# A change to a kernel

A Trainium2 kernel in raw Bass. Each change is traced through the code before it is run; then its result is given, and at the end why.

## The inputs

From the reference program:

~~~python
D_MODEL = 1024
BATCH = 1
SEQ = 128
DEPTH = 2
DEC_BATCH = 1
DEC_SEQ = 256
PAST_LEN = 128
GRID_W = 64
EPS = 1e-6
NEG_BIG = -1e30
ATTN_QBLK = 128
A_HEADS = 4
A_DIM = 32
ROPE_BASE = 10000.0
B_HEADS = 4
B_DK = 64
B_DV = 64
B_CHUNK = 32
C_HEADS = 4
C_DIM = 64
NA_WIN_H = 8
NA_WIN_W = 16
NA_QW = 16
NA_KW = NA_QW + NA_WIN_W
D_GROUPS = 4
D_GROUP_DIM = 64
A_W = A_HEADS * 2 * A_DIM
B_KW = B_HEADS * B_DK
B_VW = B_HEADS * B_DV
C_W = C_HEADS * C_DIM
D_W = D_GROUPS * D_GROUP_DIM
MIX_W = A_W + B_VW + C_W + D_W
PROJ_SPLITS = (A_W, A_W, A_W, B_KW, B_KW, B_KW, B_VW, B_VW, C_W, C_W, C_W, D_W)
PROJ_W = 3 * A_W + 3 * B_KW + 2 * B_VW + 3 * C_W + D_W
N_EXPERTS = 16
N_GROUPS = 4
TOP_K = 2
D_EXPERT = 512
kernel_name = "hybrid_dit_prefix_step"
_drawn_inputs = setup_inputs
def setup_inputs(seed: int = 0) -> dict:
    key = jax.random.key(seed)
    ks = jax.random.split(key, 26)
    f32 = jnp.float32
    nrm = lambda k, shape, s: jax.random.normal(k, shape, f32) * s
    return {
        "x_prompt": nrm(ks[0], (BATCH, SEQ, D_MODEL), 1.0),
        "x_sample": nrm(ks[1], (DEC_BATCH, DEC_SEQ, D_MODEL), 1.0),
        "cache_diff_k": nrm(ks[2], (DEC_BATCH, DEPTH, A_HEADS, PAST_LEN, 2 * A_DIM), 1.0),
        "cache_diff_v": nrm(ks[3], (DEC_BATCH, DEPTH, A_HEADS, PAST_LEN, 2 * A_DIM), 1.0),
        "cache_na_k": nrm(ks[4], (DEC_BATCH, DEPTH, C_HEADS, PAST_LEN, C_DIM), 1.0),
        "cache_na_v": nrm(ks[5], (DEC_BATCH, DEPTH, C_HEADS, PAST_LEN, C_DIM), 1.0),
        "state_hgrn": nrm(ks[6], (DEC_BATCH, DEPTH, 2, B_HEADS, B_DK, B_DV), 0.5),
        "c": nrm(ks[7], (DEC_BATCH, D_MODEL), 1.0),
        "c_ctx": nrm(ks[8], (D_MODEL,), 1.0),
        "norm1_g": 1.0 + nrm(ks[9], (DEPTH, D_MODEL), 0.05),
        "norm2_g": 1.0 + nrm(ks[10], (DEPTH, D_MODEL), 0.05),
        "ada_w": nrm(ks[11], (DEPTH, D_MODEL, 6 * D_MODEL), 0.5 * D_MODEL ** -0.5),
        "ada_b": nrm(ks[12], (DEPTH, 6 * D_MODEL), 0.02),
        "w_in": nrm(ks[13], (DEPTH, D_MODEL, PROJ_W), D_MODEL ** -0.5),
        "w_out": nrm(ks[14], (DEPTH, MIX_W, D_MODEL), MIX_W ** -0.5),
        "diff_lambda": nrm(ks[15], (DEPTH, 4, A_DIM), 0.1),
        "diff_subln_g": 1.0 + nrm(ks[16], (DEPTH, 2 * A_DIM), 0.05),
        "hgrn_lb_logits": nrm(ks[17], (DEPTH, 2, B_KW), 0.5),
        "hgrn_norm_g": 1.0 + nrm(ks[18], (DEPTH, B_DV), 0.05),
        "na_rpb": nrm(ks[19], (DEPTH, C_HEADS, 2 * NA_WIN_H - 1, 2 * NA_WIN_W - 1), 0.5),
        "router_w": nrm(ks[20], (D_MODEL, N_EXPERTS), D_MODEL ** -0.5),
        "router_b": nrm(ks[21], (N_EXPERTS,), 0.01),
        "moe_w_gate": nrm(ks[22], (DEPTH, N_EXPERTS, D_MODEL, D_EXPERT), D_MODEL ** -0.5),
        "moe_w_up": nrm(ks[23], (DEPTH, N_EXPERTS, D_MODEL, D_EXPERT), D_MODEL ** -0.5),
        "moe_w_down": nrm(ks[24], (DEPTH, N_EXPERTS, D_EXPERT, D_MODEL), D_EXPERT ** -0.5),
        "final_norm_g": 1.0 + nrm(ks[25], (D_MODEL,), 0.05),
    }
def setup_inputs(seed=0):
    import zlib
    import numpy as np
    out = dict(_drawn_inputs(seed))
    spreads = {}
    factors = {'state_hgrn': 8.0, 'hgrn_norm_g': 4.049}
    for name, (base, spread) in spreads.items():
        noise = np.random.default_rng([zlib.crc32(name.encode()), seed]).standard_normal(out[name].shape)
        drawn = base * np.exp(spread * noise) if base else spread * noise
        out[name] = __import__('jax').numpy.asarray(drawn.astype(out[name].dtype))
    for name, factor in factors.items():
        out[name] = (out[name] * factor).astype(out[name].dtype)
    return out
~~~

## The kernel

This version passes the check below. Parts that the changes do not touch are left out, as marked.

~~~python
import math
from contextlib import ExitStack
import numpy as np
import concourse.bass as bass
from concourse import mybir
F32 = mybir.dt.float32
U32 = mybir.dt.uint32
ALU = mybir.AluOpType
ACT = mybir.ActivationFunctionType
AX = mybir.AxisListType.X
P = 128
D = 1024
KC = D // P
L = 2
NT = 3
# ... lines 16 to 20 left out
NE = 16
FE = 512
FC = FE // P
BANKS = 8
# ... lines 25 to 30 left out
DCOLS = 2 * NLEV * P + 4 * P + 2
# ... lines 32 to 37 left out
EXP_PER_BODY = 4
CAP = 96
SMALL = 64
FIXED = 2
CAPS = [CAP, CAP, SMALL, CAP] + [SMALL, CAP, SMALL, CAP] * 2 + [SMALL] * 4
# ... lines 43 to 49 left out
EJOBS = ["xt0", "xt1", "zt", "a", "dn0", "dn1", "u"]
NBODY = NE // EXP_PER_BODY
LATE = 2
assert sorted(RANK_OF) == list(range(RANKS)) and RANK_OF[-LATE:] == list(range(RANKS - LATE, RANKS))
LARGE_ONLY = ("u", "dn1")
def uses_before(kind, e):
    if kind == "small":
        return sum(c == SMALL for c in CAPS[:e])
    return sum(c == CAP for c in CAPS[:e]) if kind in LARGE_ONLY else e
# ... lines 59 to 63 left out
def cap_of(i, es):
    return CAPS[i * EXP_PER_BODY + es] if isinstance(i, int) else CAPS[EXP_PER_BODY + es]
# ... lines 66 to 76 left out
    for blk, slot in list(zip(PRE[l], MIX_SLOTS[l])) + [(("expert", l, q), EXPERT_SLOTS[l][q % ESLOTS]) for q in range(3 * NE)]:
# ... lines 78 to 106 left out
    kind = what[0]
    if kind in ("cq", "ck", "cvdu"):
# ... lines 109 to 122 left out
def layer_jobs(l):
# ... lines 124 to 143 left out
    jobs += [("pos", l), ("cnt", l), ("lst", l)]
    return jobs
def place_jobs():
    place, n, uses = {}, 0, [0] * BANKS
    for l in range(L):
        for job in layer_jobs(l):
            b = n % MOD_BANK
            uses[b] += 1
            place[job] = (b, uses[b])
            n += 1
        if AHEAD[l]:
            b = EJOBS.index("u")
            uses[b] += 1
# ... lines 157 to 163 stand in the diff
            place[("cm", l, n_cm // 2, n_cm % 2)] = (b, uses[b])
    return place
def hybrid_step(nc, x_prompt, x_sample, cache_diff_k, cache_diff_v, cache_na_k, cache_na_v, state_hgrn, ada_w, ada_b,
                w_in, w_out, diff_lambda, diff_subln_g, hgrn_norm_g, router_w, router_b, moe_w_gate, moe_w_up,
                moe_w_down, final_norm_g, params, rpb_pad, consts, masks, slots0, outs):
    y_prompt, y_sample, new_diff_k, new_diff_v, new_na_k, new_na_v, new_state = outs
    place = place_jobs()
    with ExitStack() as ctx:
        def sb(name, shape, dt=F32):
            return ctx.enter_context(nc.sbuf_tensor(name, shape, dt))
        def sem(name):
            return ctx.enter_context(nc.semaphore(name))
        ring = sb("ring", [P, SLOTS, BLK])
        x = sb("x", [P, NT, D])
        extra = sb("extra", [P, ESLOTS - SLOTS, BLK])
        gate = sb("gate", [P, 2, D])
        big = sb("big", [P, 7168])
        dbuf = sb("dbuf", [P, 2 * DCOLS])
        bbuf = sb("bbuf", [P, 3852])
# ... lines 183 to 194 left out
        lst = sb("lst", [P, NE, 4], U32)
# ... lines 196 to 203 left out
        def carve(buf, at, *shape):
            names = "abcde"[:len(shape)]
            v = buf[:, at:at + int(np.prod(shape))]
            if len(shape) == 1:
                return v
            return v.rearrange(f"p ({' '.join(names)}) -> p {' '.join(names)}", **dict(zip(names, shape)))
# ... lines 210 to 221 left out
        xn = carve(big, 0, NT, D)
        htok = carve(big, 0, NT, D)
        xov = carve(big, 0, D)
        ybuf = carve(big, NT * D, 2, D)
        sS = carve(big, NT * D + 2 * D, FE)
        zb = carve(big, NT * D + 2 * D + FE, FE)
        sU = carve(big, NT * D + 2 * D + 2 * FE, FE)
        def by_chunk(v):
            return v.rearrange("p (c q) -> p q c", c=FC)
        def in_rows(v):
            return v.rearrange("p (q c) -> p q c", c=FC)
        def hidden_half(t, b):
            return htok[:, t, :].rearrange("p (k q a) -> p q k a", k=KC, q=KC)[:, 4 * b:4 * b + 4]
# ... lines 235 to 241 stand in the diff
        kT = carve(bbuf, HP * T, 2, HP, T)
        C2 = carve(bbuf, 3 * HP * T, HP, NT, 258)
        inplace = carve(bbuf, 20 * P, 2 * NT, CAP)
        record = carve(bbuf, 20 * P + 2 * NT * CAP, 2 * NT, 3, NE)
        moved_lists = carve(bbuf, 0, RANKS, 3, RANKS)
        lists = carve(bbuf, 3 * RANKS * RANKS, 3 * NE)
        picked = carve(bbuf, 3 * RANKS * RANKS + 3 * NE, RANKS, 3)
        oA, oB, oC = (tok[:, :, c:c + 256] for c in (AQ, BV, AK))
        Z = carve(dbuf, 0, 2, HP, T)
        E = carve(dbuf, 2 * HP * T, 2, HP, T)
        F = carve(dbuf, 4 * HP * T, 2, HP, T)
        dec = [dbuf[:, u * DCOLS:(u + 1) * DCOLS] for u in range(2)]
# ... lines 254 to 259 left out
        xg = carve(dbuf, 0, 2, D)
        hTg = carve(dbuf, 2 * D, 2, KC, CAP)
        zTg = carve(dbuf, 2 * D + 2 * KC * CAP, FC, CAP)
        def rows_turned(at, cap):
            return carve(dbuf, 2 * D + at * KC * CAP, KC, cap)
        def turned_rows(p, cap):
# ... lines 266 to 271 stand in the diff
        lamt = carve(mflat, 0, L, 4, 32)
        Ud = carve(hT[:, :, :].rearrange("p a b -> p (a b)"), 0, 2, 768)
        nkout = carve(rtmp, 0, H, 64)
        stout = carve(gate[:, 1, :], 0, HP, 2, 64)
# ... lines 276 to 293 left out
        places, known = cst(P), cst(2 * NT, 2)
# ... lines 295 to 322 left out
        def rtr(*shape):
            v = carve(attT[:, :, :].rearrange("p a b -> p (a b)"), rtr_at[0], *shape)
            rtr_at[0] += int(np.prod(shape))
            return v
        h2T = carve(dbuf, 0, KC, T)
        logT = carve(dbuf, KC * T, T)
        diag = carve(bbuf, 0, 4, 4, P)
        scaled = carve(bbuf, 16 * P, 512)
        logit, score, selv = rtr(NT, NE), rtr(NT, NE), rtr(NT, NE)
        eqv, oh1, oh2, rest, slotc = (rtr(NT * 4, 4) for _ in range(5))
# ... lines 333 to 339 stand in the diff
        above = rtr(RANKS, RANKS)
        perm_at = rtr_at[0]
        perm = rtr(RANKS, RANKS)
        mat, mat2 = (carve(attT[:, :, :].rearrange("p a b -> p (a b)"), at, MAXOV, NE) for at in (above_at, perm_at))
        key, erank, over, order, is_late = rtr(RANKS), rtr(NE), rtr(NE), rtr(RANKS), rtr(NE)
        oeid, orow = rtr(MAXOV), rtr(MAXOV)
        m1, m2, gsc, gsel = (rtr(NT * 4) for _ in range(4))
        gm = rtr(NT)
        den = rtr(NT)
        gates = rtr(NT, NE)
        full = [sem(f"bank{b}_filled") for b in range(BANKS)]
        free = [sem(f"bank{b}_read_out") for b in range(BANKS)]
        landed = [sem(f"slot{s}_landed") for s in range(ESLOTS)]
        d_x, d_const, d_par, d_row, d_out = (sem(n) for n in ("x_landed", "consts_landed", "params_landed", "rows_landed", "outputs_stored"))
        d_st, d_y = sem("scan_states_stored"), sem("y_stored")
        d_tabs, d_nk = sem("masks_and_records_landed"), sem("new_keys_stored")
        d_skew = sem("skew_rows_written")
        d_hrow = sem("hidden_rows_stored")
        s_inpl, s_lst = sem("slot_columns_ready"), sem("slot_lists_ready")
        d_yr = [sem(f"expert_rows_landed{t}") for t in range(NT)]
        d_g = [sem(f"gathered{i}") for i in range(2)]
        d_sc = [sem(f"expert_rows_stored{i}") for i in range(2)]
# ... lines 362 to 367 stand in the diff
        table = nc.dram_tensor("slot_table", (NE * T, 4), U32, kind="Internal").ap()
        hrow = nc.dram_tensor("hidden_rows", (T, D), F32, kind="Internal").ap()
        yrow = nc.dram_tensor("expert_rows", (2 * T, D), F32, kind="Internal").ap()
        skew = nc.dram_tensor("skew_rows", (L * H * RPB_H, GRID_W, RPER), F32, kind="Internal").ap()
        d_cache, d_state, d_bias, d_fin = (sem(n) for n in ("cache_landed", "state_landed", "bias_landed", "final_gain_landed"))
        ch_dve, ch_act, ch_pool = (sem(n) for n in ("vector_step", "scalar_step", "pool_step"))
        s_expc, s_sc, s_lbl, s_lbe = (sem(n) for n in ("exp_c_ready", "silu_c_ready", "init_exponents_ready", "init_exps_ready"))
        s_ss, s_xn = (sem(n) for n in ("sumsq_ready", "xnorm_ready"))
        s_mod, s_e, s_f, s_lf = (sem(n) for n in ("modulation_ready", "exp_z_ready", "forget_ready", "log_forget_ready"))
        s_diff, s_dec, s_X = (sem(n) for n in ("exponents_ready", "decays_ready", "operands_ready"))
        s_rope, s_bias, s_mx, s_pr, s_w = (sem(n) for n in ("rope_done", "bias_masked", "neg_max_ready", "c_latent_probs_ready", "weights_ready"))
        s_pss, s_psd, s_post = (sem(n) for n in ("sub_meansq_ready", "sub_deviations_ready", "subnorm_ready"))
        s_rows, s_half, s_up = sem("modulation_blocks_read"), sem("up_halves_copied"), sem("up_halves_added")
        s_yh = sem("result_halves_copied")
        s_diag, s_sq, s_rstd = sem("gate_diagonals_ready"), sem("head_squares_ready"), sem("head_rstd_ready")
        s_x, s_rl, s_re, s_y = (sem(n) for n in ("residual_done", "logits_ready", "router_exp_ready", "result_ready"))
        def bank(job, i=0):
            b, nth = place[job]
            return b, nth + i
        def begin(pe, job, i=0):
            b, nth = bank(job, i)
            if place[job][1] > 1:
                pe.wait_ge(free[b], nth - 1)
            return ps[:, b, :]
        def place_of(job):
            return ps[:, bank(job)[0], :]
        def ready(eng, job, i=0):
            b, nth = bank(job, i)
            eng.wait_ge(full[b], nth)
            return ps[:, b, :]
        def moved(eng, job, i=0):
            b, nth = bank(job, i)
            eng.wait_ge(free[b], nth)
        def release(eng, ins, job, i=0):
            b, nth = bank(job, i)
            ins.then_inc(free[b], 1)
            eng.wait_ge(free[b], nth)
# ... lines 405 to 408 left out
            for j in range(2):
                last_job[("wout", l, j)] = ("wo", l, j, NT - 1)
        def block_read(sp, blk):
            if blk[0] == "ada":
# ... lines 413 to 420 stand in the diff
            if q < 2:
                return ("a", "u")[q], 0
            if q in (5, 7):
                return ("dn1", 1) if q == 5 else ("a", 2)
            if q == 3 * NE - 1:
                return "dn1", NE - 1
            e, kind = divmod(q + 1, 3)
            return ("a", "u", "dn1")[kind], e - (kind == 2)
        def read_by(kind, e):
            if CAPS[e] == CAP:
                return kind
            return "dn0" if kind == "dn1" else "a"
        def product_of(l, i, es):
            kind = "u" if cap_of(i, es) == CAP else "a"
            return (kind, l), use_of(kind, i, es)
        def queue_place(kind, e):
            return next(q for q in range(3 * NE) if queued(q) == (kind, e))
        def exponents(eng, step, l, u):
# ... lines 439 to 447 left out
            step(eng.tensor_copy(out[:, at:at + P], c2[:, 1:129]))
            step(eng.tensor_copy(out[:, at + 3 * P:at + 4 * P], c2[:, 129:257]))
            step(eng.tensor_scalar(out[:, at + P:at + 2 * P], c2[:, 129:257], -1.0, c2[:, 257:258], ALU.mult, ALU.add))
# ... lines 451 to 456 stand in the diff
        def stored(eng, l, i, c):
            n = 16 * ((NE - LATE) // 2 * l + c // 2)
            if isinstance(i, int):
                if n + 16 * (EXP_PER_BODY // 2) * i > 0:
                    eng.wait_ge(d_sc[c % 2], n + 16 * (EXP_PER_BODY // 2) * i)
            else:
                eng.wait_ge(d_sc[c % 2], i * (16 * (EXP_PER_BODY // 2)) + n)
        block = ctx.enter_context(nc.Block())
        @block.sync
        def _(sp):
            sp.dma_start(par[:, :], params).then_inc(d_par, 16)
            def overflow_weights(l):
                o_ = ov[l]
                sp.wait_ge(s_nov, l + 1)
                n_ov = sp.value_load(ovt[0:1, 0:1], min_val=0, max_val=MAXOV)
                with sp.If(n_ov > 0):
                    for q in range(3, ESLOTS):
                        blk = ("expert", l, q)
                        sp.wait_ge(landed[SLOT_OF[blk]], 16 * NTH[blk])
                    sp.wait_ge(o_["table_ready"], 1)
                    with sp.Fori(0, n_ov) as r:
# ... lines 478 to 482 left out
                        sp.wait_ge(o_["tensor"], 4 * r + 4)
                        sp.sem_inc(sync_passed, 1)
# ... lines 485 to 487 left out
            def expert_block(l, j, landed_):
                kind_, e_ = queued(j)
                view, kc = {"a": (moe_w_gate, KC), "u": (moe_w_up, KC), "dn1": (moe_w_down, FC)}[kind_]
                if e_ >= FIXED:
                    if (l, e_) not in held:
                        if e_ == FIXED:
                            sp.wait_ge(s_order, l + 1)
# ... lines 495 to 498 left out
            for l in range(L):
                for i_n, blk in enumerate(ISSUE[l]):
# ... lines 501 to 509 left out
                    elif kind == "expert":
                        if j == HELD[l]:
                            sp.wait_ge(d_g[0], 16 * (NE // 2 * l + 1))
# ... lines 513 to 526 left out
                sp.wait_ge(s_late, l + 1)
# ... lines 528 to 530 left out
                for b in range(2):
                    sp.wait_ge(d_sc[b], 16 * ((NE - LATE) // 2) * (l + 1))
                for t in range(NT):
                    for k in range(2):
                        sp.dma_start(yr[k][:, t, :], yrow.rearrange("(t p k) d -> t k p d", t=NT, k=2)[t, k]).then_inc(d_yr[t], 16)
            for t in range(NT):
                sp.wait_ge(s_y, t + 1)
                sp.dma_start(y_sample[0, (t - 1) * P:t * P] if t else y_prompt[0], xn[:, t, :]).then_inc(d_y, 16)
            sp.wait_ge(d_y, 16 * NT)
            sp.wait_ge(d_out, 16 * 3 * L)
            sp.wait_ge(d_nk, 16 * L)
        @block.gpsimd
        def _(pool):
            n_pool = [0]
            def step(ins):
                n_pool[0] += 1
                ins.then_inc(ch_pool, 1)
                pool.wait_ge(ch_pool, n_pool[0])
# ... lines 549 to 559 left out
            for l in range(L):
# ... lines 561 to 588 left out
                pool.engine_nop().then_inc(s_rope, 1)
                if l == 0:
                    for rows_, src in ((yrow[0:2 * P], x_prompt[0]), (yrow[2 * P:2 * T], x_sample[0])):
                        pool.dma_start(rows_.rearrange("(p k) d -> p k d", k=2),
                                       src.unsqueeze(1).broadcast_to([src.shape[0], 2, D])).then_inc(d_init, 16)
                    pool.dma_start(skew, rpb_pad.unsqueeze(1).broadcast_to([L * H * RPB_H, GRID_W, RPER])).then_inc(d_skew, 16)
# ... lines 595 to 613 left out
                pool.tensor_tensor(bv3, bv3, namask.unsqueeze(1).broadcast_to([P, 32, GRID_W]), ALU.add).then_inc(s_bias, 1)
# ... lines 615 to 647 left out
                def gather(e):
                    cap = CAPS[e]
# ... lines 650 to 679 left out
                for e in range(NE + 1):
# ... lines 681 to 687 left out
                    if 0 < e <= NE - LATE:
                        cap = CAPS[e - 1]
                        moved(pool, ("dn0", l), e - 1)
                        if cap == CAP:
# ... lines 692 to 697 stand in the diff
        @block.scalar
        def _(act):
            n_act = [0]
            def step(ins):
                n_act[0] += 1
                ins.then_inc(ch_act, 1)
                act.wait_ge(ch_act, n_act[0])
            def apart(ins):
                n_act[0] += 1
                ins.then_inc(ch_act, 1)
            def settled():
                act.wait_ge(ch_act, n_act[0])
            def squares_of(n, t):
                if n:
                    act.wait_ge(s_x, NT * (n - 1) + t + 1)
# ... lines 713 to 716 left out
                act.activation(rs[:, t:t + 1], ss[:, t:t + 1], ACT.Sqrt, scale=1.0 / D, bias=eps).then_inc(s_ss, 1)
# ... lines 718 to 728 left out
            def rows_out(q, rows=rows):
# ... lines 730 to 732 left out
                act.activation(rows, ps[:, MOD_BANK, :], ACT.Copy).then_inc(free[MOD_BANK], 1)
# ... lines 734 to 769 left out
            for l in range(L):
# ... lines 771 to 900 left out
                def turned_out(e, at, cap):
                    p = ready(act, ("xt1", l), e)
                    release(act, act.activation(rows_turned(at, cap)[:, 4:8, :], turned_rows(p, cap), ACT.Copy), ("xt1", l), e)
                def expert(i, es, first=False, last=False, next_=True):
                    e = i * EXP_PER_BODY + es
                    if not last:
                        p = ready(act, ("a", l), e)
                        if not first:
                            moved(act, *product_of(l, i, es - 1))
                        if cap_of(i, es) == CAP:
                            act.activation(by_chunk(sS)[0:CAP], in_rows(p)[0:CAP], ACT.Silu)
# ... lines 912 to 930 stand in the diff
                            act.activation(ybuf[0:CAP, (es - 1) % 2, 0:512], p[0:CAP], ACT.Copy)
                            release(act, act.activation(ybuf[2 * QT:CAP, (es - 1) % 2, 512:1024], p[CAP:P], ACT.Copy), ("dn0", l), e - 1)
                        else:
# ... lines 934 to 941 stand in the diff
                o_ = ov[l]
                act.wait_ge(s_nov, l + 1)
                n_ov = act.value_load(ovt[0:1, 0:1], min_val=0, max_val=MAXOV)
# ... lines 945 to 951 left out
                turned_out(0, 0, CAPS[0])
                for e in range(EXP_PER_BODY):
                    expert(0, e, first=(e == 0))
                with act.Fori(1, NBODY - 1) as i:
# ... lines 956 to 962 left out
        def _(dve):
            n_dve = [0]
            def step(ins):
                n_dve[0] += 1
                ins.then_inc(ch_dve, 1)
                dve.wait_ge(ch_dve, n_dve[0])
            def apart(ins):
                n_dve[0] += 1
                ins.then_inc(ch_dve, 1)
            def settled():
                dve.wait_ge(ch_dve, n_dve[0])
# ... lines 974 to 979 left out
            def normalize(n, t):
                dve.wait_ge(s_ss, NT * n + t + 1)
                step(dve.tensor_scalar(ms[:, t:t + 1], ss[:, t:t + 1], 1.0 / D, EPS, ALU.mult, ALU.add))
                root(t, t + 1)
                if n == 2 * L:
                    dve.wait_ge(d_fin, 16)
                    dve.scalar_tensor_tensor(out=xn[:, t, :], in0=x[:, t, :], scalar=rs[:, t:t + 1], in1=fin, op0=ALU.mult, op1=ALU.mult).then_inc(s_y, 1)
                    return
                dve.tensor_scalar(xn[:, t, :], x[:, t, :], rs[:, t:t + 1], None, ALU.mult).then_inc(s_xn, 1)
                dve.wait_ge(s_xn, NT * n + t + 1)
# ... lines 990 to 1002 left out
            def scales(l, which):
# ... lines 1004 to 1007 left out
                dve.tensor_tensor(a, a, g[:, l, :].unsqueeze(2).broadcast_to([P, KC, 2]), ALU.mult).then_inc(s_mod, 1)
# ... lines 1009 to 1031 left out
            def gated(l, b, t):
# ... lines 1033 to 1035 left out
                xs = x[:, t, b * 512:(b + 1) * 512]
# ... lines 1037 to 1039 left out
                else:
                    ins.then_inc(s_x, 1)
                    dve.wait_ge(s_x, NT * 2 * l + t + 1)
# ... lines 1043 to 1106 left out
            for l in range(L):
# ... lines 1108 to 1204 left out
                def head_rstd(n):
# ... lines 1206 to 1208 left out
                    dve.engine_nop().then_inc(s_rstd, 1)
# ... lines 1210 to 1264 left out
                dve.engine_nop().then_inc(s_rl, 1)
# ... lines 1266 to 1301 left out
                dve.tensor_tensor(inplace, places[:, 0:CAP].unsqueeze(1).broadcast_to([P, 2 * NT, CAP]),
                                  place6.unsqueeze(2).broadcast_to([P, 2 * NT, CAP]), ALU.is_equal).then_inc(s_inpl, 1)
# ... lines 1304 to 1313 left out
                dve.tensor_scalar(lst[0:CAP, 0:FIXED, 0], p[0:CAP, 0:FIXED], float(EMPTY), None, ALU.add).then_inc(s_lst, 1)
                release(dve, dve.tensor_copy(lists[0:CAP], p[0:CAP, 0:3 * NE]), ("lst", l))
# ... lines 1316 to 1322 left out
                step(dve.tensor_scalar(lst[0:CAP, 0:FIXED, 1], lists[0:CAP, NE:NE + FIXED], float(EMPTY), None, ALU.add))
                dve.tensor_copy(lst[0:CAP, 0:FIXED, 2].bitcast(F32), lists[0:CAP, 2 * NE:2 * NE + FIXED]).then_inc(s_lst, 1)
                def in_order():
                    step(dve.tensor_tensor(perm, rank_at.unsqueeze(2).broadcast_to([P, RANKS, RANKS]),
                                           erank[:, FIXED:NE].unsqueeze(1).broadcast_to([P, RANKS, RANKS]), ALU.is_equal))
                    step(dve.tensor_tensor(above, perm, eidx[:, FIXED:NE].unsqueeze(1).broadcast_to([P, RANKS, RANKS]), ALU.mult))
# ... lines 1329 to 1332 left out
                    step(dve.tensor_reduce(picked[0:CAP], moved_lists[0:CAP], AX, ALU.add))
                    step(dve.tensor_scalar(lst[0:CAP, FIXED:NE, 0:2], picked[0:CAP, :, 0:2], float(EMPTY), None, ALU.add))
                    dve.tensor_copy(lst[0:CAP, FIXED:NE, 2].bitcast(F32), picked[0:CAP, :, 2]).then_inc(s_perm, 1)
                    dve.wait_ge(s_perm, l + 1)
# ... lines 1337 to 1354 stand in the diff
                        dve.tensor_tensor(sU.rearrange("p (c q) -> p c q", c=FC)[0:2 * QT], sU.rearrange("p (c q) -> p c q", c=FC)[0:2 * QT],
                                          p.rearrange("p (q c) -> p c q", c=FC)[0:2 * QT], ALU.add).then_inc(s_up, 1)
                        dve.wait_ge(s_up, n_u + uses_before("u", NE) * l + 1)
                        moved(dve, ("a", l), e)
                        release(dve, dve.scalar_tensor_tensor(out=zb[0:CAP], in0=sS[0:CAP], scalar=gate_of(e)[0:CAP], in1=sU[0:CAP],
                                                              op0=ALU.mult, op1=ALU.mult), ("u", l), n_u)
                    if not first and cap_of(i, es - 1) == CAP:
                        n_dn = use_of("dn1", i, es - 1)
                        p = ready(dve, ("dn1", l), n_dn)
                        stored(dve, l, i, es - 1)
                        half = ybuf[0:2 * QT, (es - 1) % 2, 512:1024]
                        dve.tensor_copy(half, p[2 * QT:P]).then_inc(s_yh, 1)
                        dve.wait_ge(s_yh, n_dn + uses_before("dn1", NE) * l + 1)
                        release(dve, dve.tensor_tensor(half, half, p[0:2 * QT], ALU.add), ("dn1", l), n_dn)
# ... lines 1369 to 1371 left out
                with dve.If(n_ov > 0):
# ... lines 1373 to 1403 left out
                    with dve.Fori(0, n_ov) as r:
# ... lines 1405 to 1415 left out
                        sub(dve.tensor_copy(zTg.rearrange("p a b -> p (a b)"), ps[:, 4, 0:FC * CAP]), 3)
                        dve.wait_ge(o_["tensor"], 4 * r + 4)
                        sub(dve.tensor_copy(ybuf[0:CAP, 0, :], ps[0:CAP, 5:7, :].rearrange("p a b -> p (a b)")), 4)
                        dve.wait_ge(o_["stored"], 16 * r + 16)
                dve.wait_ge(s_lst, 2 * l + 2)
                turned_out(0, 0, CAPS[0])
                in_order()
                if AHEAD[l]:
                    modulation(group(*AHEAD[l][-1]))
                step(dve.tensor_scalar(is_late, erank, float(RANKS - LATE), None, ALU.is_ge))
                step(dve.tensor_tensor(tmp3, both, is_late.unsqueeze(1).unsqueeze(1).broadcast_to([P, 2, NT, NE]), ALU.mult))
# ... lines 1427 to 1436 stand in the diff
                    for e in range(EXP_PER_BODY):
                        expert(i, e)
# ... lines 1439 to 1470 stand in the diff
                blk = (kind, l, j)
                pe.wait_ge(landed[SLOT_OF[blk]], 16 * NTH[blk])
                return ring[:, SLOT_OF[blk], :].rearrange("p (k n) -> p k n", k=KC)
            def fill(ins, job, i=0):
                ins.then_inc(full[bank(job, i)[0]], 1)
# ... lines 1476 to 1525 left out
            for l in range(L):
# ... lines 1527 to 1611 left out
                            kw = {"tile_position": (r.start, 0)} if m == "A" else {}
# ... lines 1613 to 1627 left out
                def grams(u, g):
# ... lines 1629 to 1632 left out
                    for k in range(4 * g, min(4 * g + 4, GRAM)):
                        last = []
# ... lines 1635 to 1793 left out
                def turn(kind, e, srcs):
                    p = begin(pe, (kind, l), e)
                    for n, s in enumerate(srcs):
                        ins = pe.transpose(p[:, n * CAP:(n + 1) * CAP], s, ident[0:CAP, 0:CAP])
                    fill(ins, (kind, l), e)
                def turn_rows(i, es):
                    pe.wait_ge(d_g[es % 2], i * (16 * EXP_PER_BODY // 2) + 16 * (NE // 2 * l + es // 2 + 1))
# ... lines 1801 to 1804 left out
                def expert(i, es, first=False, last=False, next_=True):
                    e = i * EXP_PER_BODY + es
                    def block(kind, back, kc):
                        if isinstance(i, int):
                            blk = ("expert", l, queue_place(kind, e - back))
                            pe.wait_ge(landed[SLOT_OF[blk]], 16 * NTH[blk])
                        else:
                            blk = ("expert", l, 3 * (EXP_PER_BODY + es) + {"a": -1, "u": 0, "dn1": 1}[kind])
                            per_body = 3 * EXP_PER_BODY // ESLOTS
                            pe.wait_ge(landed[SLOT_OF[blk]], i * (16 * per_body) + 16 * (NTH[blk] - per_body))
                        return slot_of(SLOT_OF[blk]).rearrange("p (k n) -> p k n", k=kc)
                    if not last:
                        for b in range(2):
                            moved(pe, (f"xt{b}", l), e)
                        large = cap_of(i, es) == CAP
                        h = rows_turned(es % 2, cap_of(i, es))
                        wg = block("a", 0, KC)
                        wu = block("u", 0, KC)
                        p = begin(pe, ("a", l), e)
                        for k in range(KC):
                            for g in range(4):
                                third = min(g, 2) if large else g % 2
# ... lines 1827 to 1835 stand in the diff
                        n_u = use_of("u", i, es)
                        p = begin(pe, ("u", l), n_u)
                        for k in range(KC // 2):
                            for g in range(4):
                                third, kk = g % 2, k + (KC // 2) * (g // 2)
                                ins = quarter(p, g, h[:, kk, QT * third:QT * (third + 1)], wu[:, kk, :], k == 0, k == KC // 2 - 1)
# ... lines 1842 to 1856 stand in the diff
                        for f in range(FC // 2):
                            for g in range(4):
                                third, ff = g % 2, f + (FC // 2) * (g // 2)
                                ins = quarter(p, g, z[:, ff, QT * third:QT * (third + 1)], w[:, ff, 512:1024], f == 0, f == FC // 2 - 1)
                        fill(ins, ("dn1", l), n_dn)
# ... lines 1862 to 1864 left out
                with pe.If(n_ov > 0):
                    for kind in EJOBS:
                        later = 1 if AHEAD[l] and kind == "u" else 0
                        if place[(kind, l)][1] - 1 - later > 0:
                            pe.wait_ge(free[place[(kind, l)][0]], place[(kind, l)][1] - 1 - later)
                    with pe.Fori(0, n_ov) as r:
# ... lines 1871 to 1885 left out
                        for b in range(2):
                            ins = matmuls(ps[0:CAP, 5 + b, :], [(zTg[:, f, :], wd[:, f, b * 512:(b + 1) * 512]) for f in range(FC)])
# ... lines 1888 to 1895 left out
                for e in range(EXP_PER_BODY):
                    expert(0, e, first=(e == 0))
                with pe.Fori(1, NBODY - 1) as i:
                    for e in range(EXP_PER_BODY):
                        expert(i, e)
# ... lines 1901 to 1921 stand in the diff
    def dft(n):
        ang = 2 * np.pi * (np.outer(np.arange(n), np.arange(n)) % n) / n
        return np.cos(ang), np.sin(ang)
# ... lines 1925 to 1948 left out
    parts.append(np.tile(np.arange(P, dtype=np.float64), (P, 1)))
# ... lines 1950 to 1997 left out
~~~

## The check

Each version is built for the chip and then run in the instruction-level simulator with its race detector on. The run must end, and the outputs must be finite and agree with the reference within bounds. A version can fail by a data race, a semaphore race, a deadlock, NaN or inf, wrong values, a read of memory that it has not written, or a refusal by the build. The simulator fills memory that was never written with NaN and refuses most reads of bytes that still belong to an earlier tile.

## Change 1, to the kernel above

~~~diff
--- before.py
+++ after.py
@@ -157,7 +157,10 @@
             place[("mod", group(*AHEAD[l][-1]))] = (b, uses[b])
         for b, kind in enumerate(EJOBS):
             place[(kind, l)] = (b, uses[b] + 1)
-            uses[b] += uses_before(kind, NE)
+            uses[b] += uses_before(kind, NE) - (kind == "dn0")
+        b = EJOBS.index("dn1")
+        uses[b] += 1
+        place[("dnz", l)] = (b, uses[b])
         for n_cm, kind in enumerate(("xt0", "xt1", "a", "u", "zt", "dn0")):
             b = EJOBS.index(kind)
             uses[b] += 1
@@ -235,7 +238,7 @@
         def by_row(v):
             return v.rearrange("p (q a k) -> p q k a", q=4, k=KC)
         yr = [carve(buf, 0, NT, D) for buf in (big, bbuf)]
-        late = carve(bbuf, NT * D, LATE, NT, P)
+        late = carve(bbuf, NT * D, NT, P)
         fin = ring[:, SLOTS - 1, 0:D]
         junk = carve(big, 2 * NT * D, D)
         qT = carve(bbuf, 0, HP, T)
@@ -266,6 +269,7 @@
             return p[:, 0:4 * CAP].rearrange("p (a b) -> p a b", a=4)[:, :, 0:cap]
         def products_turned(cap):
             return carve(dbuf, 2 * D + 2 * KC * CAP, FC, cap)
+        last_products = carve(dbuf, 2 * D, FC, SMALL)
         mflat = mprod[:, :, :].rearrange("p a b -> p (a b)")
         rows2 = carve(dbuf, 2 * D + 2 * KC * CAP + FC * CAP, 512)
         rows = rtmp[:, :]
@@ -333,7 +337,7 @@
         both, tmp3 = strided(oh1, 0, [NT * NE, 2], [NE, NT], [1, NE]), rtr(2, NT, NE)
         slotf = rtr(NT, 2)
         place6, kept = rtr(2 * NT), rtr(2 * NT)
-        tokf = rtr(LATE, NT)
+        tokf = rtr(NT)
         posn, selm = rtr(NT, NE), rtr(NT, NE)
         cnt, novv, pin, pexc, ex2 = (rtr(NE) for _ in range(5))
         above_at = rtr_at[0]
@@ -362,6 +366,7 @@
         s_sel, s_nov = (sem(n) for n in ("choices_ready", "overflow_count_ready"))
         s_order, s_perm, s_silu = (sem(n) for n in ("expert_order_ready", "ordered_lists_ready", "small_silu_ready"))
         s_late, s_kept, d_init = sem("late_rows_known"), sem("rows_of_kept_picks"), sem("expert_rows_first_written")
+        s_fold, s_sum, s_px = sem("late_rows_gated"), sem("picks_summed"), sem("picks_added_to_residual")
         sync_passed, pool_passed = sem("sync_passed"), sem("pool_passed")
         ov = [{k: sem(f"ov{l}_{k}") for k in ("weights_landed", "tensor", "vector", "scalar", "list_landed", "gathered", "stored",
                                         "table_cleared", "slots_scattered", "blocks_again", "slots_ready", "table_ready", "vector_step")} for l in range(L)]
@@ -413,8 +418,11 @@
                 sp.wait_ge(s_rows, MOD_ORDER.index(blk[1:]) + 1)
             elif blk[0] == "expert":
                 kind, e = queued(blk[2])
-                kind = read_by(kind, e)
-                ready(sp, (kind, blk[1]), uses_before(kind, e))
+                if (kind, e) == ("dn1", NE - 1):
+                    ready(sp, ("dnz", blk[1]))
+                else:
+                    kind = read_by(kind, e)
+                    ready(sp, (kind, blk[1]), uses_before(kind, e))
             else:
                 ready(sp, last_job[blk])
         def queued(q):
@@ -451,6 +459,8 @@
             step(eng.tensor_scalar(out[:, at + 2 * P:at + 3 * P], c2[:, 1:129], -1.0, c2[:, 128:129], ALU.mult, ALU.add))
             eng.tensor_copy(out[:, at + 4 * P:at + 4 * P + 2], strided(c2, 128, [129, 2])).then_inc(s_diff, 1)
             eng.wait_ge(s_diff, l * len(UNITS) + u + 1)
+        def late_rows(s):
+            return ybuf[:, s, :]
         def gate_of(e):
             at = slice(e, e + 1) if isinstance(e, int) else bass.ds(e, 1)
             return lst[:, at, 2].bitcast(F32)
@@ -692,6 +702,11 @@
                             moved(pool, ("dn1", l), uses_before("dn1", e - 1))
                         pool.indirect_dma_start(yrow, bass.IndirectOffsetOnAxis(lst[0:cap, e - 1, 1:2], 0), ybuf[0:cap, (e - 1) % 2, :], None,
                                                 bounds_check=2 * T - 1, oob_is_err=False).then_inc(d_sc[(e - 1) % 2], 16)
+                for t in range(NT - 1):
+                    y = yr[0][:, t, :]
+                    pool.wait_ge(s_sum, NT * l + t + 1)
+                    step(pool.tensor_tensor(y, y, gate[:, min(t, 1), :], ALU.mult))
+                    pool.tensor_tensor(x[:, t, :], x[:, t, :], y, ALU.add).then_inc(s_px, 1)
                 if l == L - 1:
                     pool.dma_start(fin, final_norm_g.partition_broadcast(P)).then_inc(d_fin, 16)
             pool.wait_ge(d_st, 16 * HP * 2 * L)
@@ -912,19 +927,15 @@
                             release(act, act.activation(by_chunk(sU)[2 * QT:CAP], in_rows(p)[CAP:P], ACT.Copy), ("a", l), e)
                         else:
                             act.activation(by_chunk(sS)[0:SMALL], in_rows(p)[SMALL:P], ACT.Silu).then_inc(s_silu, 1)
-                    if not first:
+                    if not first and (last or next_):
                         p, cap = ready(act, ("zt", l), e - 1), cap_of(i, es - 1)
-                        release(act, act.activation(products_turned(cap), turned_rows(p, cap), ACT.Copy), ("zt", l), e - 1)
-                    if last:
-                        act.wait_ge(s_late, l + 1)
-                        first_picks(0)
-                        first_picks(1)
+                        release(act, act.activation(last_products if last else products_turned(cap), turned_rows(p, cap), ACT.Copy), ("zt", l), e - 1)
                     if next_:
                         turned_out(e + 1, (es + 1) % 2, cap_of(i, es + 1))
                     if not last and cap_of(i, es) == CAP:
                         p = ready(act, ("u", l), use_of("u", i, es))
                         act.activation(by_chunk(sU)[0:2 * QT], in_rows(p)[2 * QT:P], ACT.Copy).then_inc(s_half, 1)
-                    if not first:
+                    if not first and next_:
                         p = ready(act, ("dn0", l), e - 1)
                         stored(act, l, i, es - 1)
                         if cap_of(i, es - 1) == CAP:
@@ -934,8 +945,10 @@
                             act.activation(ybuf[0:SMALL, (es - 1) % 2, 0:512], p[0:SMALL], ACT.Copy)
                             release(act, act.activation(ybuf[0:SMALL, (es - 1) % 2, 512:1024], p[SMALL:P], ACT.Copy), ("dn0", l), e - 1)
                     if last:
-                        first_picks(2)
                         act.activation(rneg[:, 0, :], eps, ACT.Sqrt)
+                        act.wait_ge(s_late, l + 1)
+                        for t in range(NT):
+                            first_picks(t)
                 def first_picks(t):
                     act.wait_ge(d_yr[t], 32 * (l + 1))
                     act.activation(yr[0][:, t, :], yr[0][:, t, :], ACT.Copy, scale=kept[:, t:t + 1]).then_inc(s_kept, 1)
@@ -1337,18 +1350,21 @@
                 def turned_out(e, at, cap):
                     p = ready(dve, ("xt0", l), e)
                     release(dve, dve.tensor_copy(rows_turned(at, cap)[:, 0:4, :], turned_rows(p, cap)), ("xt0", l), e)
-                def expert(i, es, first=False, last=False, next_=True):
+                def expert(i, es, first=False, next_=True):
                     e = i * EXP_PER_BODY + es
                     if next_:
                         turned_out(e + 1, (es + 1) % 2, cap_of(i, es + 1))
-                    if not last and cap_of(i, es) == SMALL:
+                    else:
+                        p, cap = ready(dve, ("zt", l), e - 1), cap_of(i, es - 1)
+                        release(dve, dve.tensor_copy(products_turned(cap), turned_rows(p, cap)), ("zt", l), e - 1)
+                    if cap_of(i, es) == SMALL:
                         p = ready(dve, ("a", l), e)
                         dve.wait_ge(s_silu, use_of("small", i, es) + uses_before("small", NE) * l + 1)
                         ready(dve, ("zt", l), e - 1)
                         out, silu = (v.rearrange("p (c q) -> p c q", c=FC)[0:SMALL] for v in (zb, sS))
                         release(dve, dve.scalar_tensor_tensor(out=out, in0=silu, scalar=gate_of(e)[0:SMALL], in1=p.rearrange("p (q c) -> p c q", c=FC)[0:SMALL],
                                                               op0=ALU.mult, op1=ALU.mult), ("a", l), e)
-                    elif not last:
+                    else:
                         n_u = use_of("u", i, es)
                         p = ready(dve, ("u", l), n_u)
                         dve.wait_ge(s_half, n_u + uses_before("u", NE) * l + 1)
@@ -1427,10 +1443,13 @@
                 step(dve.tensor_reduce(kept, tmp3.rearrange("p k t e -> p (k t) e"), AX, ALU.add))
                 step(dve.scalar_tensor_tensor(out=kept, in0=place6, scalar=float(CAPS[-1]), in1=kept, op0=ALU.is_lt, op1=ALU.mult))
                 dve.tensor_scalar(kept, kept, -1.0, 1.0, ALU.mult, ALU.add).then_inc(s_late, 1)
-                for t in range(NT):
-                    step(dve.tensor_scalar(tokf[0:CAP, :, t], lst[0:CAP, NE - LATE:NE, 0], -float(P * t), None, ALU.add))
-                step(dve.tensor_tensor(late[0:CAP].rearrange("p j t c -> p (j t) c"), places[0:CAP].unsqueeze(1).broadcast_to([CAP, LATE * NT, P]),
-                                       tokf[0:CAP].rearrange("p j t -> p (j t)").unsqueeze(2).broadcast_to([CAP, LATE * NT, P]), ALU.is_equal))
+                for j in range(LATE):
+                    for t in range(NT):
+                        apart(dve.tensor_scalar(tokf[SMALL * j:SMALL * (j + 1), t:t + 1], lst[0:SMALL, NE - LATE + j, 0:1],
+                                                -float(P * t), None, ALU.add))
+                settled()
+                step(dve.tensor_tensor(late, places.unsqueeze(1).broadcast_to([P, NT, P]), tokf.unsqueeze(2).broadcast_to([P, NT, P]),
+                                       ALU.is_equal))
                 for e in range(EXP_PER_BODY):
                     expert(0, e, first=(e == 0))
                 with dve.Fori(1, NBODY - 1) as i:
@@ -1439,32 +1458,54 @@
                 def summed(t):
                     dve.wait_ge(s_kept, NT * l + t + 1)
                     y = yr[0][:, t, :]
-                    step(dve.scalar_tensor_tensor(out=y, in0=yr[1][:, t, :], scalar=kept[:, NT + t:NT + t + 1], in1=y, op0=ALU.mult, op1=ALU.add))
-                def completed(t):
-                    for b in range(2):
-                        job = ("cm", l, t, b)
-                        p = ready(dve, job)
-                        y = yr[0][:, t, b * 512:(b + 1) * 512]
-                        release(dve, dve.tensor_tensor(y, y, p, ALU.add), job)
+                    dve.scalar_tensor_tensor(out=y, in0=yr[1][:, t, :], scalar=kept[:, NT + t:NT + t + 1], in1=y, op0=ALU.mult,
+                                             op1=ALU.add).then_inc(s_sum, 1)
+                    dve.wait_ge(s_sum, NT * l + t + 1)
+                def gated_rows(j):
+                    job, n = (("dn0", l), NE - 2) if j == 0 else (("dnz", l), 0)
+                    p, r = ready(dve, job, n), slice(SMALL * j, SMALL * (j + 1))
+                    for s in range(2):
+                        for b in range(2):
+                            h = slice(SMALL * b, SMALL * (b + 1))
+                            c = slice(512 * b, 512 * (b + 1))
+                            if j == 0 and b == 0:
+                                dve.wait_ge(d_sc[s], 16 * ((NE - LATE) // 2) * (l + 1))
+                            ins = dve.tensor_tensor(late_rows(s)[r, c], p[h], gate[h, s, c], ALU.mult)
+                            if 2 * s + b == 3:
+                                release(dve, ins, job, n)
+                            elif j == 0:
+                                step(ins)
+                            else:
+                                ins.then_inc(s_fold, 1)
+                def added(t):
                     y = yr[0][:, t, :]
                     step(dve.tensor_tensor(y, y, gate[:, min(t, 1), :], ALU.mult))
-                    dve.tensor_tensor(x[:, t, :], x[:, t, :], y, ALU.add).then_inc(s_x, 1)
+                    step(dve.tensor_tensor(x[:, t, :], x[:, t, :], y, ALU.add))
+                def completed(t):
+                    if t < NT - 1:
+                        dve.wait_ge(s_px, (NT - 1) * l + t + 1)
+                    for b in range(2):
+                        job, xs = ("cm", l, t, b), x[:, t, b * 512:(b + 1) * 512]
+                        p = ready(dve, job)
+                        release(dve, dve.tensor_tensor(xs, xs, p, ALU.add), job)
+                    dve.engine_nop().then_inc(s_x, 1)
                     dve.wait_ge(s_x, NT * (2 * l + 1) + t + 1)
                 for e in range(EXP_PER_BODY):
                     expert(NBODY - 1, e, next_=(e < EXP_PER_BODY - 1))
                 for s in range(2):
                     for b in range(2):
                         moved(dve, ("gbc", l, 1, s, b))
+                gated_rows(0)
                 summed(0)
+                gated_rows(1)
                 summed(1)
-                expert(NBODY, 0, last=True, next_=False)
+                completed(0)
                 summed(2)
-                completed(0)
+                added(2)
                 completed(1)
-                normalize(2 * l + 2, 0)
                 completed(2)
-                normalize(2 * l + 2, 1)
-                normalize(2 * l + 2, 2)
+                for t in range(NT):
+                    normalize(2 * l + 2, t)
         @block.tensor
         def _(pe):
             def slot(l, kind, j):
@@ -1827,9 +1868,11 @@
                                 w = wu if (g == 3 if large else g < 2) else wg
                                 ins = quarter(p, g, h[:, k, QT * third:QT * (third + 1)], w[:, k, :], k == 0, k == KC - 1)
                         fill(ins, ("a", l), e)
-                    if not first:
-                        moved(pe, *product_of(l, i, es - 1))
-                        turn("zt", e - 1, [zb[0:CAP, f * P:(f + 1) * P] for f in range(FC)])
+                    def turn_products(es):
+                        moved(pe, *product_of(l, i, es))
+                        turn("zt", i * EXP_PER_BODY + es, [zb[0:CAP, f * P:(f + 1) * P] for f in range(FC)])
+                    if not first and not last:
+                        turn_products(es - 1)
                     if next_:
                         turn_rows(i, es + 1)
                     if not last and large:
@@ -1842,15 +1885,18 @@
                         fill(ins, ("u", l), n_u)
                     if not first:
                         before_large = cap_of(i, es - 1) == CAP
-                        z = products_turned(cap_of(i, es - 1))
+                        z = last_products if last else products_turned(cap_of(i, es - 1))
                         w = block("dn1", 1, FC)
                         moved(pe, ("zt", l), e - 1)
-                        p = begin(pe, ("dn0", l), e - 1)
+                        job = (("dnz", l), 0) if last else (("dn0", l), e - 1)
+                        p = begin(pe, *job)
                         for f in range(FC):
+                            if f == FC // 2 and not last and not next_:
+                                turn_products(es)
                             for g in range(4):
                                 third, b = (min(g, 2), g // 3) if before_large else (g % 2, g // 2)
                                 ins = quarter(p, g, z[:, f, QT * third:QT * (third + 1)], w[:, f, b * 512:(b + 1) * 512], f == 0, f == FC - 1)
-                        fill(ins, ("dn0", l), e - 1)
+                        fill(ins, *job)
                     if not first and before_large:
                         n_dn = use_of("dn1", i, es - 1)
                         p = begin(pe, ("dn1", l), n_dn)
@@ -1901,21 +1947,15 @@
                 for e in range(EXP_PER_BODY):
                     expert(NBODY - 1, e, next_=(e < EXP_PER_BODY - 1))
                 expert(NBODY, 0, last=True, next_=False)
-                def returned(t, j):
-                    for b in range(2):
-                        cap = CAPS[NE - LATE + j]
-                        ins = pe.matmul(place_of(("cm", l, t, b)), late[0:cap, j, t, :], ybuf[0:cap, j, b * 512:(b + 1) * 512],
-                                        start=(j == 0), stop=(j == LATE - 1))
-                        if j == LATE - 1:
-                            fill(ins, ("cm", l, t, b))
-                moved(pe, ("dn0", l), NE - 2)
                 for t in range(NT):
                     for b in range(2):
-                        begin(pe, ("cm", l, t, b))
-                    returned(t, 0)
-                    if t == 0:
-                        moved(pe, ("dn0", l), NE - 1)
-                    returned(t, 1)
+                        job, s = ("cm", l, t, b), min(t, 1)
+                        p = begin(pe, job)
+                        if t == 0 or (t, b) == (1, 0):
+                            pe.wait_ge(s_fold, 3 * l + 2 * s + b + 1)
+                        if (t, b) == (1, 1):
+                            moved(pe, ("dnz", l))
+                        fill(pe.matmul(p, late[:, t, :], late_rows(s)[:, b * 512:(b + 1) * 512], start=True, stop=True), job)
                 if l < L - 1:
                     keep_running(9)
 def constants():
~~~

### Trace

1. Hunks in order.
 - `place_jobs`: "dn0" loses a use; "dnz" takes one on the dn1 bank, before the "cm" jobs.
 - `late` becomes [P, NT, P]; `last_products` is 256 floats of `dbuf`; `tokf` shrinks to NT; semaphores `s_fold`, `s_sum`, `s_px` are new.
 - `block_read`: the last down block waits on "dnz".
 - Pool: gates and adds picks for t = 0, 1, before the `fin` DMA.
 - Scalar: skips the "zt" copy for expert 14 and the "dn0" copies for 14 and 15; first picks move to the end.
 - Vector: copies "zt" 14, builds `late` on 128 partitions, adds `gated_rows`, `added`, and a new `completed`.
 - Tensor: turns expert 15's products inside expert 14's down loop; fills "dnz"; one matmul per "cm".

2. Use counts. "dn0" has 15 uses, experts 0 to 14. `CAPS` has seven entries of 96, so "dn1" has uses 0 to 6 and "dnz" is the next on bank 5. Its `begin` waits for `nth - 1`, the release of the seventh large remainder. "cm" (2,1) sits on the dn0 bank and begins only after dn0 use 14 is released, which `gated_rows(0)` does through `release(dve, ins, job, n)` with n = NE-2 = 14. No count is left without a releaser.

3. Do any waits on dn0 use 15 survive? Pool waits `moved(pool, ("dn0", l), e - 1)` only up to e = 14, use 13. Sync's wait for the last down block now goes to "dnz". Tensor's two old waits are removed with `returned`. Scalar's copy at es = 3 is off because `next_` is false, and its `last` call also has `next_` false. The printed lines hold none.

4. Last body, es = 3, e = 15. Tensor fills a(15), then `turn_products(2)`: it waits for a(14)'s release and transposes zt(14). Vector takes the `else` branch, since `next_` is false, copies zt(14) into `products_turned(64)` and releases it; Scalar's copy is guarded by `last or next_`, so there is one releaser. Could Vector overwrite products that dn0(13) is still reading? MATMULs complete in program order on TensorE, as the Trainium skill's page "TensorE: Matmul & The Clock Gate" says, so the zt(14) fill follows dn0(13).

5. Vector then waits for a(15), the Silu and zt(14), and writes `zb` for 15. Scalar's Silu waits only for a(15) and a(14)'s release. Tensor begins dn0(14), and at f = 2 runs `turn_products(3)`: it needs a(15) released and zt(14) free, both given by Vector before anything that needs dn0(14). The transposes go to the zt bank, so the open accumulation in dn0 keeps its bits. No cycle forms here.

6. Does zt(15)'s copy hit live data? `last_products` covers `dbuf` floats 2048 to 2303. `rows_turned(0, 64)`, used by expert 14, starts there; expert 15 uses at = 1, from 2816; `products_turned` starts at 3584 and may still be in use by dn0(14). Expert 14's gate/up matmuls precede zt(15) on Tensor, and Scalar waits for zt(15). The overlap is dead by then.

7. Last call: i = 4, es = 0, e = 16. `block("dn1", 1, FC)` finds expert 15's block; `moved(pe, ("zt", l), 15)` waits for Scalar. `z` is [P, 4, 64], slices 0:32 and 32:64. Groups 0, 1 give partitions 0 to 63 (columns 0 to 511), and groups 2, 3 give 64 to 127 (columns 512 to 1023). This agrees with `h` and `c` in `gated_rows`.

8. `gated_rows` operands: `p[h]` in PSUM and `gate[h, s, c]` in SBUF both start at 64b; the output starts at 64j. Only one SBUF tensor input exists, so the quadrant hang of the Trainium skill's page "VectorE: DVE Perf Modes" cannot apply to it. Output shifts already occur in `dve.tensor_copy(half, p[2 * QT:P])`. The four (j, b) blocks fill all 128 × 1024 elements of each `late_rows(s)`, so the matmul meets no missing row.

9. Are `ybuf` bytes still being stored? Experts 0 to 13 give seven stores per parity; Vector waits `d_sc[s]` for 16·7·(l+1) before the first write of each s. This also covers rows 64 to 95, which j = 1 rewrites later. Writers by Scalar or Vector are ordered through Pool's `moved` and the store.

10. `s_fold`: three increments per layer, all from Vector, a strict FIFO queue. Tensor waits 3l+1, 3l+2, 3l+3 for (0,0), (0,1), (1,0); (1,1) waits for the dnz release, and t = 2 reuses s = 1. Each j = 0 part was waited for by Vector before j = 1. Values match in layer 1 too: 4, 5, 6.

11. `late`: `tokf` partition 64j + r holds list j's token minus 128t; the six instructions are closed by `settled()`. Every partition is written. `places` is tiled over all rows. `late` ends at float 3072 + 384 = 3456 of 3852, inside its old range. Both late capacities are 64, so no listed row is dropped. Shrinking `tokf` shifts later fp32 carves by 3 elements, still 4-byte aligned.

12. Pool's sum. It waits `s_sum` 3l+1 and 3l+2; Vector increments once per `summed`. Gate readiness reaches Pool through Vector's `moved(dve, ("gbc", ...))` ahead of `gated_rows(0)`. The two Pool instructions are separated by `step`. `s_px` rises by two per layer and `completed(t)` waits 2l+t+1 for t = 0, 1; t = 2 is added by Vector with `step`. All operands are SBUF, so Pool touches no PSUM. The result is x + gate·picks + gated late rows, the same sum regrouped.

13. `xn` aliases `yr[0]`. `normalize` runs after all three `completed` calls, so Pool has finished with tiles 0 and 1. Scalar's squares wait `s_x`, incremented by an `engine_nop` after the waited releases; each count is NT·(2l+1)+t+1.

14. Deadlock across the tail: Scalar copies zt(15) before waiting for `s_late` and rows. Vector's `summed(0)` waits for Scalar, not for dnz. Tensor's dnz needs Scalar's zt(15) copy, the landed down block and Vector's earlier release of the dn1 bank. Pool needs Vector's sums, and `completed(0)` comes after `summed(1)`. For l = 1 the `fin` DMA comes later than before and is now behind `summed(1)`, hence behind dnz; its consumer is the final `normalize`, after Vector's `s_px` waits. Nothing loops.

15. The bodies of `keep_running` and of the Sync lines around the row loads are left out; no finding rests on them. The riskiest new access is the gated late rows written over `ybuf`, closed by `dve.wait_ge(d_sc[s], 16 * ((NE - LATE) // 2) * (l + 1))`, with Tensor's reads closed by `s_fold` and the dnz release. No fault was reached; the forecast is a pass.

Verdict before the run: it passes the check (chance of passing: 84 in 100).

### Result

The version passed the check. It also gave the right result on a Trainium2 chip.

## Why change 1 passed

A near version failed with a data race:

~~~text
RaceCondition: Single-core race (core 0)
WRITE(dbuf) without proper synchronization with prior op READ(dbuf) which is PE instruction #1922, but this WRITE is only synchronized with PE instructions through #1919.
Prior Instruction I-8937 :  PE Matmult out=[dt.float32@ps_set+264192:[[4096, 32], [1, 512]]] in=[dt.float32@ring_set+10752:[[16384, 128], [1, 512]], dt.float32@dbuf_set+3712:[[4612, 128], [1, 32]]] start_tensor_calc=False stop_tensor_calc=False tile_size=(128, 32) tile_position=(0, 64) 
[cut]
~~~

From that version to this one:

~~~diff
--- before.py
+++ after.py
@@ -270,4 +270,5 @@
         def products_turned(cap):
             return carve(dbuf, 2 * D + 2 * KC * CAP, FC, cap)
+        last_products = carve(dbuf, 2 * D, FC, SMALL)
         mflat = mprod[:, :, :].rearrange("p a b -> p (a b)")
         rows2 = carve(dbuf, 2 * D + 2 * KC * CAP + FC * CAP, 512)
@@ -929,5 +930,5 @@
                     if not first and (last or next_):
                         p, cap = ready(act, ("zt", l), e - 1), cap_of(i, es - 1)
-                        release(act, act.activation(products_turned(cap), turned_rows(p, cap), ACT.Copy), ("zt", l), e - 1)
+                        release(act, act.activation(last_products if last else products_turned(cap), turned_rows(p, cap), ACT.Copy), ("zt", l), e - 1)
                     if next_:
                         turned_out(e + 1, (es + 1) % 2, cap_of(i, es + 1))
@@ -1885,5 +1886,5 @@
                     if not first:
                         before_large = cap_of(i, es - 1) == CAP
-                        z = products_turned(cap_of(i, es - 1))
+                        z = last_products if last else products_turned(cap_of(i, es - 1))
                         w = block("dn1", 1, FC)
                         moved(pe, ("zt", l), e - 1)
~~~

The easiest place to break is expert 15's turned products. In the last body, `turn_products(es)` runs at `f == FC // 2`, inside expert 14's down loop, so the "zt" fill comes before that loop's f = 2 and f = 3 matmuls. Scalar waits only for this fill before its copy. In the near version the copy went to `products_turned(cap)`, from which expert 14 is still read.

The message shows the read. `dbuf` float 3712 is 2048 + 1536 + 2·64, which is f = 2 of `products_turned(64)`. The ring offset 10752 is 8192 + 2·1024 + 512, again f = 2, second half. Column tile 64 is group 2. The write is ordered only through PE #1919, likely the last transpose, and the read is #1922. The writer is not named; the only write that the differing lines move is Scalar's zt(15) copy.

Here `last_products` takes floats 2048 to 2303. Their last readers are expert 14's gate and up matmuls on `rows_turned(0, 64)`, issued before zt(15). Expert 15's rows start at 2816.

The deciding rule is the message's: a write must be synchronized with earlier reads of its bytes. A fill covers only matmuls up to its own; the Trainium skill's page "TensorE: Matmul & The Clock Gate" says MATMULs complete in program order.

The trace in hindsight. Step 6 decided it: it put `last_products` at floats 2048 to 2303, kept it off 3584, which "may still be in use by dn0(14)", and showed the old rows there dead. The near run confirms that use. Step 15 named the `ybuf` writes as riskiest; the run that failed broke at step 6's place.



Step 7's row layout rests on the left-out body of `quarter` and value of `QT`; the message's 32-wide output at column tile 64 supports both. Step 15 sets aside `keep_running` and the Sync lines. The simulator pass settles there the doubts about deadlock and the `s_fold`, `s_px` and "dnz" counts; the right result on the chip was reported separately.

To carry over. When a transpose is moved into the middle of a matmul loop, check that the buffer its copy fills is not read by the rest of that loop, since the transpose's semaphore covers only matmuls issued before it.
